# A change to a kernel

A Trainium2 kernel in raw Bass. Each change is traced through the code before it is run; then its result is given, and at the end why.

## The inputs

From the reference program:

~~~python
D_MODEL = 1024
BATCH = 1
SEQ = 1024
DEPTH = 1
PLE_DIM = 256
EXPAND = 2
D_MIX = EXPAND * D_MODEL
D_HGRN = D_MIX // 2
D_FOX = D_MIX - D_HGRN
HGRN_HEAD_DIM = 128
HGRN_HEADS = D_HGRN // HGRN_HEAD_DIM
FOX_HEAD_DIM = 64
FOX_HEADS = D_FOX // FOX_HEAD_DIM
HGRN_CHUNK = 32
FOX_BLOCK = 128
NORM_EPS = 1e-6
D_IN = 4 * D_HGRN + 4 * D_FOX + FOX_HEADS
SPLIT_POINTS = tuple(D_HGRN * j for j in range(1, 5)) + tuple(4 * D_HGRN + D_FOX * j for j in range(1, 5))
DEPTH_2 = 2
GRID_W = 64
CTX_LEN = 256
N_MIXERS = 2
HEAD_DIM = 64
N_HEADS = D_MODEL // HEAD_DIM
A_KV_HEADS = 4
A_GROUPS = N_HEADS // A_KV_HEADS
A_WINDOW = 128
A_BLOCK = 128
A_INNER = N_HEADS * HEAD_DIM
A_KV_DIM = A_KV_HEADS * HEAD_DIM
A_IN_DIM = 2 * A_INNER + 2 * A_KV_DIM
B_KH_MAX = 8
B_KW = 16
B_QW = 16
B_REG_W = 2 * B_KW
B_INNER = N_HEADS * HEAD_DIM
B_IN_DIM = 4 * B_INNER
ROPE_BASE = 10000.0
LN_EPS = 1e-5
NEG_INF = -1e30
DEEPNORM_ALPHA = (2.0 * DEPTH_2) ** 0.25
N_LAYERS_B = DEPTH_2 // 2
def setup_inputs(seed=0):
    out = dict(first_inputs(seed))
    for name, value in second_inputs(seed + 1).items():
        if name != "x":
            out[name + "_2"] = value
    return out
def setup_inputs(seed=0):
    import zlib
    import numpy as np
    out = dict(_drawn_inputs(seed))
    spreads = {}
    factors = {'b_ada_2': 8.0, 'a_sink_2': 45.56, 'b_rel_bias_2': 4.457, 'ctx_2': 2.828}
    for name, (base, spread) in spreads.items():
        noise = np.random.default_rng([zlib.crc32(name.encode()), seed]).standard_normal(out[name].shape)
        drawn = base * np.exp(spread * noise) if base else spread * noise
        out[name] = __import__('jax').numpy.asarray(drawn.astype(out[name].dtype))
    for name, factor in factors.items():
        out[name] = (out[name] * factor).astype(out[name].dtype)
    return out
~~~

## The kernel

This version passes the check below. Parts that the changes do not touch are left out, as marked.

~~~python
from contextlib import ExitStack
import numpy as np
import concourse.bass as bass
from concourse import mybir
F32 = mybir.dt.float32
F32R = mybir.dt.float32r
I32 = mybir.dt.int32
ALU = mybir.AluOpType
ACT = mybir.ActivationFunctionType
AX = mybir.AxisListType.X
ds = bass.ds
P = 128
T = 1024
D = 1024
C = 256
TC = T + C
KT = D // P
CH = 512
# ... lines 19 to 24 left out
GRID_W = 64
# ... lines 26 to 30 left out
V_NORM, V_GN, V_FINAL, V_LNG, V_LNB, V_BADA, V_LB, V_END = 0, 8, 16, 24, 40, 56, 104, 112
# ... lines 32 to 34 left out
U_FZ = U_HGRN + 4 * HG
U_FOX = U_FZ + 2
# ... lines 37 to 45 left out
def build_program(nc, a):
# ... lines 47 to 51 left out
    with ctx:
        ps = ctx.enter_context(nc.psum_tensor("ps", [P, 8 * CH], F32))
        def bank(b, n=1):
            return ps[:, b * CH:(b + n) * CH]
        h_dram = nc.dram_tensor("residual", [KT, P, TC], F32).ap()
# ... lines 57 to 64 left out
        gates = sb("gates", [P, 2, KT, 3])
# ... lines 66 to 78 left out
        w_used = sem("w_used")
# ... lines 80 to 89 left out
        def keep_busy(pe, b, n):
            for i in range(n):
                pe.matmul(ps[:, b * CH:b * CH + P], ones_mean[:], ones_mean[:], start=i == 0, stop=i == n - 1)
        def token_means(pe, src, cols, b, k, n=KT):
# ... lines 94 to 97 left out
        def broadcast_means(pe, src, cols, b, start, stop):
            for c in range(0, cols, CH):
                w = min(CH, cols - c)
                mm = pe.matmul(ps[:, b * CH + c:b * CH + c + w], ones_mean[:], src[:, c:c + w], start=start, stop=stop)
            return mm
# ... lines 103 to 123 left out
        def spread_rows(pe, cols, diag, b, norm, busy=0):
# ... lines 125 to 130 left out
        def project(pe, n, slot, hi, lo, chunks, done, tiles=range(KT), first=0, start=True, stop=True, last=True,
                    ready=None, tiles_outer=False, late=None):
# ... lines 133 to 244 left out
        scores = sb("scores", [P, 8, P], at=ph2)
# ... lines 246 to 308 left out
        for seq, ch in enumerate(H_CHUNKS):
# ... lines 310 to 864 left out
        class Flow:
# ... lines 866 to 931 left out
            def seg_groups(self, seg):
                where = {}
                for qi, blk in enumerate(self.segments[seg]):
                    for l0, vb in blk["chunks"]:
                        where.setdefault(vb, {})[qi] = l0
                both = [vb for vb in where if len(where[vb]) == 2]
                alone = [vb for vb in where if len(where[vb]) == 1]
                groups = []
                for vb in both:
                    items = [(hd, qi, where[vb][qi]) for hd in range(2) for qi in range(2)]
                    groups.append((items, [(0, CH, vb, 0, 0)] if self.shared else
                                   [(2 * P * hd, 2 * P, vb, hd, 2 * P * hd) for hd in range(2)]))
                for i in range(0, len(alone), 2):
                    items, adds = [], []
                    for vb in alone[i:i + 2]:
                        (qi, l0), = where[vb].items()
                        for hd in range(2):
                            adds.append((P * len(items), P, vb, hd, 2 * P * hd + P * qi))
# ... lines 950 to 956 stand in the diff
                FULL = 3 * KT
                self.user = {}
                def chunks_of(units, scores_before, side_by_side=False):
                    new = []
                    parts = [(unit, i) for unit in units for i in range(len(unit[3]))]
                    if side_by_side:
                        parts.sort(key=lambda part: part[1] >= 2)
                    for (kind, it, unit, spans), i in parts:
                        c0, n = spans[i]
                        last, seq = i == len(spans) - 1, len(self.chunks)
                        beside = side_by_side and seq < 4
                        b = (self.p_bank, self.p_bank + 1, self.o_bank, self.o_bank + 1)[seq] if beside \
# ... lines 969 to 976 stand in the diff
                        self.user[b] = ch["out"]
                        self.chunks.append(ch)
                        new.append(ch)
                    return new
                def group(kind, it, **more):
                    g = {"kind": kind, "n": count["G"], "it": it, **more}
                    count["G"] += 1
                    if kind != "N":
                        count["high"] += 1
# ... lines 986 to 992 stand in the diff
                for ch in first[4 if side_by_side else 0:]:
                    self.lead += [("F", FULL), ("E", ch)]
                self.turns = []
# ... lines 996 to 1002 stand in the diff
                    for seg, blocks in enumerate(self.segments):
                        row = []
                        for qi, blk in enumerate(blocks):
                            for piece in range(len(blk["pieces"])):
                                count["S"] += 1
                                row.append({"n": count["S"], "it": it, "seg": seg, "qi": qi, "blk": blk, "piece": piece,
                                            "end": piece == len(blk["pieces"]) - 1, "head": not piece and not qi,
                                            "u": self.first_unit(seg) + 2 * qi, "ready": ready})
                        scores.append(row)
                    count["U"] += self.NU
                    def fill_to(n):
                        n = min(n, FULL * len(fill))
                        while at["fill"] < n:
                            part = min(n - at["fill"], FULL - at["fill"] % FULL)
                            steps.append(("F", part))
# ... lines 1018 to 1024 stand in the diff
                    def score(s):
# ... lines 1026 to 1033 stand in the diff
                            n -= 1
# ... lines 1035 to 1041 stand in the diff
                        if what == "S":
                            score(x)
                            exponentials(2)
                            due += [(x, hd) for hd in range(2) if x["end"]]
                        else:
                            steps.append(("T", group("VT", it, chunk=x)))
# ... lines 1048 to 1052 left out
                    if final_turn:
                        n_groups = last_fill
                    todo, waiting, done = [], None, 0
                    def event():
                        if todo:
                            what, *rest = todo.pop(0)
                            steps.append(("T", group("N", it, seg=rest[0], seg_n=rest[1])) if what == "N" else
# ... lines 1060 to 1066 stand in the diff
                            steps.append(("T", g))
                            l_turned[seg % 2] = g["n"] + 1
                            exponentials(1)
                            share = -(-len(pending) // (len(rows) - i))
                            for s in pending[:share]:
# ... lines 1072 to 1079 left out
                            if waiting:
                                steps.append(("V", waiting))
                                if waiting["ends"]:
                                    s0 = (waiting["seg"], waiting["seg_n"])
# ... lines 1084 to 1095 left out
                    s0 = (waiting["seg"], waiting["seg_n"])
# ... lines 1097 to 1117 left out
            def free(self, b):
                return [[(self.shifted, self.count["S"]), (self.freed, self.count["G"]), (self.left, self.count["seg"]),
                         self.user[b] if b >= self.p_bank else None][b // 2]]
            def projections(self, pe, hi, lo, ready, before):
                group = [ch for ch in self.chunks if ch["beside"]]
                for chunks in ([group] if group else []) + [[ch] for ch in self.chunks if not ch["beside"]]:
# ... lines 1124 to 1130 left out
                    for k in range(KT):
                        if ready and chunks[0]["seq"] == 0:
                            pe.wait_ge(*ready(k))
                        for ch in chunks:
                            b, slot = ch["bank"] * CH, ch["unit"] % 2
                            for p, (w, u) in enumerate(((whi, hi), (whi, lo), (wlo, hi))):
                                mm = pe.matmul(ps[:, b:b + ch["n"]], w(slot, k), u[:, k, ch["c0"]:ch["c0"] + ch["n"]],
                                               start=k == 0 and p == 0, stop=k == KT - 1 and p == 2)
                                if k == KT - 1 and p == 2:
                                    mm.then_inc(w_used if ch["last"] else self.chunk, 1)
# ... lines 1141 to 1143 left out
            def pe(self, pe, steps, flow, before):
                for step in steps:
# ... lines 1146 to 1148 left out
                    elif step[0] == "S":
# ... lines 1150 to 1155 left out
                        runs = s["blk"]["pieces"][s["piece"]]["runs"]
# ... lines 1157 to 1259 left out
            def dve(self, dve, steps, start, masks, evacuate, load):
                for step in steps:
                    if step[0] == "S":
# ... lines 1263 to 1269 left out
                        for i in range(len(rows[0])):
# ... lines 1271 to 1273 left out
                            for hd in range(2):
# ... lines 1275 to 1278 left out
                                ins = dve.tensor_tensor_reduce(
# ... lines 1280 to 1282 left out
                        ins.then_inc(self.shifted, 1)
# ... lines 1284 to 1303 left out
                    elif step[0] == "I":
                        _, seg, exped = step
# ... lines 1306 to 1311 left out
                    elif step[0] == "O":
                        _, it, seg, seg_n = step
# ... lines 1314 to 1322 left out
                    elif step[0] == "Y":
                        _, it, cols = step
                        y = self.y[:, cols]
                        dve.wait_ge(self.gated, self.turns0 + it + 1)
                        dve.drain()
                        dve.tensor_tensor(y, y, self.silu[:, cols], ALU.mult).then_inc(self.gathered, 1)
                    elif step[0] == "D":
                        _, it, cols = step
# ... lines 1331 to 1342 left out
        def causal_block(b):
            w = (b + 1) * P
            pieces = [{"l0": c, "runs": [(0, c, min(w - c, CH))]} for c in range(0, w, CH)]
# ... lines 1346 to 1356 left out
        cond_set = sem("cond_set")
        cond_loaded = sem("cond_loaded")
# ... lines 1359 to 1365 stand in the diff
        def fox_before(ch):
            return [(h_s, 7 * HG - 3 + 3 * ch["seq"])] if ch["seq"] < 2 else []
# ... lines 1368 to 1382 left out
        def fox_evacuate_act(act, ch):
            src, cols = fox.projected(ch), slice(ch["c0"], ch["c0"] + ch["n"])
            if ch["kind"] == "Q":
                act.wait_ge(fox.scored, ch["scored"])
                nc.scalar.activation(fox.q_hi[:, cols], src, ACT.Copy, scale=HD ** -0.5).then_inc(fox.high_out, 1)
            elif ch["kind"] == "K":
                act.wait_ge(fox.scored, ch["scored"])
# ... lines 1390 to 1394 left out
        def fox_act(act):
            def load(act, it, scores):
                if it == PAIRS:
                    return
                act.wait_ge(fox.shifted, scores)
# ... lines 1400 to 1604 left out
        def ple_act(act):
# ... lines 1606 to 1615 left out
            with act.Fori(0, KT // 2) as i:
                for m in range(2):
                    act.wait_ge(g_chunk, i * 2 + (m + 1))
                    act.wait_ge(w_used, i * 2 + (U_GATE + m + 1))
                    nc.scalar.activation(sig[:, 0, :], bank(2 * m, 2), ACT.Sigmoid).then_inc(g_sig, 1)
# ... lines 1621 to 1624 left out
        def ple_dve(dve):
            for k in range(KT):
                dve.wait_ge(h_hi_set, k + 1)
                if k == KT - 4:
                    dve.wait_ge(w_used, U_PLE + 2)
# ... lines 1630 to 1654 left out
        def store_h3(act):
# ... lines 1656 to 1659 left out
            act.dma_start(h_dram[:, :, T:TC].rearrange("k p t -> p k t"), ctx_in[:]).then_inc(h_stored, 16)
# ... lines 1661 to 1669 left out
        def scale_h3(dve):
            for k in range(KT):
                dve.scalar_tensor_tensor(h_sb[:, k, :], h_sb[:, k, :], vecs[:, V_FINAL + k:V_FINAL + k + 1],
                                         bank(6, 2), ALU.mult, ALU.mult).then_inc(n4_h, 1)
        class Layer:
            def __init__(self, l, name, n_out, cols, first=None, by_parts=False):
# ... lines 1676 to 1695 left out
                self.c_ctx = sb(f"{name}_c_ctx", [P, C], at=area)
# ... lines 1697 to 1699 left out
                area = ctx.enter_context(ExitStack())
                self.diag = sb(f"{name}_diag", [P, cols], at=area)
# ... lines 1702 to 1708 stand in the diff
                self.res_loaded = s["res_loaded"]
# ... lines 1710 to 1716 stand in the diff
            def span(self, b, waits=(), ctx_waits=()):
                return [(slice(t, t + n), ps[:, b * CH + t:b * CH + t + n],
                         {0: list(waits), T: list(ctx_waits)}.get(t, [])) for t, n in self.chunks]
            def flat(self, b):
                return ps[:, b * CH:b * CH + self.cols]
            def load_parts(self, sp, mixer):
                sp.wait_ge(w_used, self.n_out)
# ... lines 1724 to 1729 left out
                if self.by_parts:
                    sp.wait_ge(mixer.spilled_early, 32 * (mixer.early0 + len(mixer.early)))
# ... lines 1732 to 1734 left out
                load(KT - 1, mixer.late if self.by_parts else slice(0, self.cols), self.y_last)
            def pe(self, pe, mixer):
                last = (self.y_last, 32 * (self.l + 1))
                def ready(k):
                    return (self.y_first, 32 * (KT - 1) * (self.l + 1)) if k < KT - 1 else (
                        (self.y_early, 32 * len(mixer.early)) if self.by_parts else last)
                for k in range(KT):
# ... lines 1742 to 1771 stand in the diff
                                   start=True, stop=True)
                return mm
            def act(self, act, mixer):
                for s, v in mixer.quiet():
                    act.wait_ge(s, v)
                def residual(i):
                    for m in range(2):
                        act.wait_ge(self.added, i * 2 + self.base)
                        act.dma_start(self.res[:, m, :], h_dram[i * 2 + m, :, 0:self.cols]).then_inc(self.res_loaded, 16)
# ... lines 1781 to 1791 left out
                    nc.scalar.activation(self.cond[:], self.cond[:], ACT.Silu).then_inc(cond_set, 1)
                def squares(j, cols=slice(0, self.cols), n=0):
# ... lines 1794 to 1815 stand in the diff
                if self.l == 0:
                    for k in range(KT):
                        act.wait_ge(self.centred, self.base + k + 1)
                        act.dma_start(h_dram[k, :, 0:T], self.h[:, k, 0:T]).then_inc(b_stored, 16)
            def dve(self, dve, meanwhile=None):
# ... lines 1821 to 1828 stand in the diff
                    dve.wait_ge(ada_loaded[step // 2], 16 * (PAIRS_ADA // 4 + 1))
                    for j in range(2):
                        w = self.ada_w[:, 2 * (step % 2) + j, :]
                        dve.drain()
                        ins = dve.tensor_tensor_reduce(self.ada_x[:], w, self.cond[:], 1.0, small[:, 0:1], ALU.mult,
                                                       ALU.add, ada[:, 40 + 2 * step + j, 0:1])
                    ins.then_inc(ada_done, 1)
# ... lines 1836 to 1839 left out
                def from_centre(j, cols=slice(0, self.cols)):
                    dve.drain()
                    buf = self.t2[:, j % 2, :]
                    lat = slice(cols.start, min(cols.stop, T))
                    if lat.stop > lat.start:
                        ins = dve.scalar_tensor_tensor(buf[:, lat], ps[:, 6 * CH + lat.start:6 * CH + lat.stop], -8.0,
                                                       self.h[:, j, lat], ALU.mult, ALU.add)
                    if cols.stop > T:
                        ins = dve.scalar_tensor_tensor(buf[:, T:TC], self.c_ctx[:], -8.0, self.h[:, j, T:TC],
                                                       ALU.mult, ALU.add)
                    ins.then_inc(self.early_set, 1)
                def add_square(j, cols=slice(0, self.cols), n=0):
                    dve.wait_ge(self.early_sq, self.early0 + j + n + 1)
# ... lines 1853 to 1859 stand in the diff
                        dve.tensor_tensor_reduce(self.t2[:, 1, j * P:(j + 1) * P], src, ident, 8.0, small[:, 0:1],
                                                 ALU.mult, ALU.add, self.c_tok[:, j:j + 1])
                for k in range(KT):
# ... lines 1863 to 1869 stand in the diff
                    if l == 1:
                        dve.wait_ge(rows_loaded, 16)
                        dve.scalar_tensor_tensor(self.res[:, m, :], self.res[:, m, :], vecs[:, V_LNG + k:V_LNG + k + 1],
                                                 self.rows[:], ALU.mult, ALU.mult)
# ... lines 1874 to 1896 stand in the diff
                            ins.then_inc(self.added, 1)
                        if k == KT - 1:
                            dve.drain()
                            dve.tensor_tensor(self.acc[:, cols], self.acc[:, cols], self.h[:, k, cols], ALU.add
                                              ).then_inc(self.last_summed, 1)
                            from_centre(k, cols)
                            if part == 0:
                                add_square(k, cols).then_inc(self.squared, 1)
# ... lines 1905 to 1920 stand in the diff
                    elif k == 5:
                        from_centre(5)
                        add_square(5)
                    elif k == 6:
# ... lines 1925 to 1934 stand in the diff
                dve.drain()
# ... lines 1936 to 1947 stand in the diff
                dve.tensor_tensor(self.h[:, k, :], self.h[:, k, :], self.flat(3), ALU.subtract
# ... lines 1949 to 1955 stand in the diff
                                             vecs[:, V_LNG + 8 * self.l + k:V_LNG + 8 * self.l + k + 1],
                                             ps[:, 0:T], ALU.mult, ALU.mult).then_inc(self.normed, 1)
        class Modulated:
            def __init__(self, l, name, u, source, rows, first=None):
                self.l, self.u, self.source, self.rows = l, u, source, rows
                self.area = ctx.enter_context(ExitStack())
                self.hi = sb(f"{name}_u_hi", [P, KT, TC], F32R, self.area)
# ... lines 1963 to 1976 left out
            def act(self, act, i):
                for k in range(KT):
                    s = i * KT + k
                    act.wait_ge(self.made, self.base + s + 1)
                    n = (T, C)[i]
                    nc.scalar.activation(self.hi[:, k, self.part(i)], self.u[:, s % 2, 0:n], ACT.Identity,
                                         bias=mod_shift[:, self.l, k, i:i + 1]).then_inc(self.hi_set, 1)
            def dve(self, dve, i):
                n = (T, C)[i]
                def low(k):
                    s = i * KT + k
                    dve.wait_ge(self.hi_set, self.base + s + 1)
# ... lines 1989 to 1991 left out
                for k in range(KT):
# ... lines 1993 to 1995 left out
                    if rows is None:
                        ins = dve.tensor_scalar(u, self.source(k, i), g, None, ALU.mult)
                    else:
                        ins = dve.scalar_tensor_tensor(u, self.source(k, i), g, rows, ALU.mult, ALU.mult)
                    ins.then_inc(self.made, 1)
# ... lines 2001 to 2005 left out
        def window_block(b):
# ... lines 2007 to 2011 left out
            runs = [(CH - n, lo * P, n)] if n else []
            runs.append((CH, T, C))
            chunks = [(c * P, P, lo + c) for c in range(hi - lo)] + [(n + c * P, P, 8 + c) for c in range(2)]
# ... lines 2015 to 2037 left out
        def wa_chunks(pe, j, parts, waits=(), ready=None):
# ... lines 2039 to 2091 left out
        def wa_act(act):
            for j in range(2):
# ... lines 2094 to 2110 left out
                for g in range(4):
# ... lines 2112 to 2116 left out
                    for hd in range(2):
                        ins = nc.scalar.copy(wa.q2[hd][rows_of(hd), :], wa.y[rows_of(hd), :])
                    ins.then_inc(a_hi, 1)
                    for c, (t, n) in enumerate(layer_a.chunks):
                        if c < 2:
                            act.wait_ge(wa.chunk, j * 20 + (2 * (3 + 2 * g) + c + 1))
                        else:
                            act.wait_ge(w_used, j * 10 + (U_A + 4 + 2 * g))
                        ins = nc.scalar.activation(wa.silu[:, t:t + n], ps[:, 3 * CH + t:3 * CH + t + n], ACT.Silu)
                    ins.then_inc(a_g, 1)
                    wa.act(act, it)
                    wa.finish_act(act, it, it, TC)
        def wa_dve(dve):
# ... lines 2130 to 2132 left out
            with dve.Fori(0, 2) as j:
# ... lines 2134 to 2146 left out
                for kk in range(2):
                    r = rows_of(kk)
                    for half in range(2):
                        ins = dve.tensor_tensor(wa_k2b[kk][rows_of(half), :], wa.y[r, :],
                                                wa_k2a[kk][r, :].bitcast(F32), ALU.subtract)
                ins.then_inc(a_lo, 1)
                for g in range(4):
# ... lines 2154 to 2156 left out
                    for hd in range(2):
                        r = rows_of(hd)
                        ins = dve.tensor_tensor(wa.q2[hd][rows_of(1 - hd), :], wa.y[r, :],
                                                wa.q2[hd][r, :].bitcast(F32), ALU.subtract)
                    ins.then_inc(a_lo, 1)
                    dve.drain()
                    def masks(u):
                        blk = wa.blocks[u // 2]
# ... lines 2165 to 2187 left out
        nb = Flow("nb", [[near_block(b), near_block(b + 1)] for b in (0, 2, 6, 4)], False, True, fox)
# ... lines 2189 to 2198 left out
        T_SPANS = [(0, CH), (CH, CH)]
        TC_SPANS = T_SPANS + [(T, C)]
        def nb_units(it, kinds):
            spans = {"Q": T_SPANS, "K": TC_SPANS, "V": TC_SPANS, "G": T_SPANS}
            return [(kind, it, U_B + 4 * it + "QKVG".index(kind), spans[kind]) for kind in kinds]
# ... lines 2204 to 2210 stand in the diff
            def before_scores(s):
                return [(rows_saved, 1)] if s["n"] == 1 else []
            flow = nb.projections(pe, mod_b.hi, mod_b.lo, mod_b.ready, before)
            nb.pe(pe, nb.lead, flow, before_scores)
            for steps in nb.turns:
                nb.pe(pe, steps, flow, before_scores)
# ... lines 2217 to 2219 left out
        def nb_act(act):
            def evacuate(act, ch):
                src, cols = nb.projected(ch), slice(ch["c0"], ch["c0"] + ch["n"])
                if ch["kind"] == "Q":
                    act.wait_ge(nb.scored, ch["scored"])
                    nc.scalar.activation(nb.q_hi[:, cols], src, ACT.Copy, scale=HD ** -0.5).then_inc(nb.high_out, 1)
                elif ch["kind"] == "K":
                    act.wait_ge(nb.scored, ch["scored"])
                    nc.scalar.copy(nb.k_hi[0][:, cols], src).then_inc(nb.high_out, 1)
                elif ch["kind"] == "V":
                    nc.scalar.copy(nb.vt[:, cols], src).then_inc(nb.act_out, 1)
                else:
                    nc.scalar.copy(nb.silu[:, cols], src).then_inc(nb.act_out, 1)
            def load(act, it, scores):
                if it == PAIRS:
                    return
                act.wait_ge(nb.shifted, scores)
# ... lines 2237 to 2261 left out
        def nb_dve(dve):
            def evacuate(dve, ch):
                src, cols = nb.projected(ch), slice(ch["c0"], ch["c0"] + ch["n"])
                if ch["kind"] == "Q":
                    dve.wait_ge(nb.high_out, ch["out"][1])
                    dve.scalar_tensor_tensor(nb.q_lo[:, cols], src, HD ** -0.5, nb.q_hi[:, cols].bitcast(F32),
                                             ALU.mult, ALU.subtract).then_inc(nb.dve_out, 1)
                elif ch["kind"] == "K":
                    dve.wait_ge(nb.high_out, ch["out"][1])
                    dve.tensor_tensor(nb.k_lo[0][:, cols], src, nb.k_hi[0][:, cols].bitcast(F32),
                                      ALU.subtract).then_inc(nb.dve_out, 1)
            def masks(it, s, hd):
                if s["blk"]["mid"]:
                    return [(0, CH, nb_mid[:, hd, 0:CH])] if s["piece"] == 0 else [(CH, P + C, nb_mid[:, hd, CH:])]
                c0 = (s["blk"]["first_row"] + 6) * GRID_W
# ... lines 2277 to 2284 left out
        rows_loaded = sem("rows_loaded")
# ... lines 2286 to 2288 left out
        def store_rows(act):
            act.wait_ge(mod_b.made, mod_b.base + KT)
# ... lines 2291 to 2293 left out
        def store_b(act):
            for k in range(KT):
                act.wait_ge(layer_b.normed, k + 1)
                nc.scalar.activation(layer_b.h[:, k, :], layer_b.h[:, k, :], ACT.Identity,
                                     bias=vecs[:, V_LNB + KT + k:V_LNB + KT + k + 1]).then_inc(out_set, 1)
# ... lines 2299 to 2376 left out
def _unit(w, c0, width=P):
    cols = w[:, c0:c0 + width]
    if cols.shape[1] < width:
        cols = np.concatenate([cols, np.zeros((w.shape[0], width - cols.shape[1]), w.dtype)], 1)
# ... lines 2381 to 2386 left out
    units = []
# ... lines 2388 to 2435 left out
    for part in range(4):
# ... lines 2437 to 2472 left out
~~~

## The check

Each version is built for the chip and then run in the instruction-level simulator with its race detector on. The run must end, and the outputs must be finite and agree with the reference within bounds. A version can fail by a data race, a semaphore race, a deadlock, NaN or inf, wrong values, a read of memory that it has not written, or a refusal by the build. The simulator fills memory that was never written with NaN and refuses most reads of bytes that still belong to an earlier tile. The race detector takes semaphore waits and drains, with what follows from them, as order. Queue order serves between TensorE's matmuls and transposes, except in the row-tile case below; on another engine it does not order a compute instruction's write after an earlier compute instruction's read, whatever the distance. It also counts as data races, when nothing orders them, two engines on one PSUM bank and 32-partition quadrant, reads included; two matmuls from different row tiles of one tiling mode into one bank and quadrant; and two Pool instructions in which different Q7 cores both read or both write the same 16 partitions, the cores being counted from each operand's start partition. A wait on an engine's compute instruction covers its earlier compute instructions. Most reads of SBUF or PSUM bytes last written under another tensor's name are refused, padding included.

## Change 1, to the kernel above

~~~diff
--- before.py
+++ after.py
@@ -950,7 +950,16 @@
                             items.append((hd, qi, l0))
                     groups.append((items, adds))
                 return groups
-            def plan(self, before, turns, final, tables, last_fill, side_by_side=False):
+            def pieces_until(self, kind, c0, n):
+                last, at = 0, 0
+                for blk in (blk for blocks in self.segments for blk in blocks):
+                    for piece in blk["pieces"]:
+                        at += 1
+                        spans = [(blk["b"] * P, P)] if kind == "Q" else [(key, w) for _, key, w in piece["runs"]]
+                        if any(a < c0 + n and c0 < a + w for a, w in spans):
+                            last = at
+                return last
+            def plan(self, before, turns, final, tables, last_fill, side_by_side=False, ahead_by=0):
                 self.chunks = []
                 self.count = count = dict(self.follows.count) if self.follows else {
                     "chunk": 0, "S": 0, "G": 0, "high": 0, "seg": 0, "U": 0, "act": 0, "dve": 0}
@@ -969,8 +978,10 @@
                             else self.p_bank + seq % 2
                         count[final[kind]] += 1
                         count["chunk"] += not last
+                        after = self.pieces_until(kind, c0, n) if kind in "QK" and self.turns is not None else 0
                         ch = {"kind": kind, "it": it, "unit": unit, "c0": c0, "n": n, "first": i == 0,
-                              "last": last, "seq": seq, "scored": scores_before, "bank": b, "beside": beside,
+                              "last": last, "seq": seq, "scored": scores_before + after, "after": after,
+                              "bank": b, "beside": beside,
                               "waits": self.user.get(b),
                               "done": (w_used, unit + 1) if last else (self.chunk, count["chunk"]),
                               "out": ({"act": self.act_out, "dve": self.dve_out}[final[kind]], count[final[kind]])}
@@ -986,7 +997,7 @@
                         g["high"] = count["high"]
                     return g
                 self.seg0 = count["seg"]
-                self.lead, l_turned = [], [0, 0]
+                self.lead, l_turned, self.turns = [], [0, 0], None
                 first = chunks_of(before, count["S"], side_by_side)
                 if side_by_side:
                     self.lead += [("F", 4 * FULL)] + [("E", ch) for ch in first[:4]]
@@ -996,7 +1007,7 @@
                 n_scores = sum(len(blk["pieces"]) for blocks in self.segments for blk in blocks)
                 ready = self.chunks[-1]["out"]
                 for it, units in enumerate(turns):
-                    fill = chunks_of(units, count["S"] + n_scores)
+                    fill = chunks_of(units, count["S"])
                     steps, held = [], []
                     at = {"fill": 0, "S": 0}
                     scores, base_u = [], count["U"]
@@ -1018,7 +1029,7 @@
                             at["fill"] += part
                             if at["fill"] % FULL == 0:
                                 ch = fill[at["fill"] // FULL - 1]
-                                if ch["kind"] in "QK" and at["S"] < n_scores:
+                                if at["S"] < ch["after"] or held:
                                     held.append(ch)
                                 else:
                                     steps.append(("E", ch))
@@ -1026,8 +1037,8 @@
                         s["l_free"] = l_turned[s["seg"] % 2]
                         steps.append(("S", s))
                         at["S"] += 1
-                        if at["S"] == n_scores:
-                            steps.extend(("E", ch) for ch in held)
+                        while held and held[0]["after"] <= at["S"]:
+                            steps.append(("E", held.pop(0)))
                     def exponentials(n):
                         while due and n:
                             steps.append(("X", *due.pop(0)))
@@ -1035,7 +1046,9 @@
                     due, final_turn = [], it == len(turns) - 1
                     values = [ch for ch in fill if ch["kind"] == "V"]
                     lead = FULL * len(values)
-                    places = [(6 + (lead - 14) * i // len(scores[0]), "S", s) for i, s in enumerate(scores[0])]
+                    ahead = scores[0] + scores[1][:ahead_by]
+                    sizes = [sum(n for _, _, n in s["blk"]["pieces"][s["piece"]]["runs"]) + 3 * P // 2 for s in ahead]
+                    places = [(6 + (lead - 14) * sum(sizes[:i]) // sum(sizes), "S", s) for i, s in enumerate(ahead)]
                     places += [(FULL * (i + 1) + 9, "T", ch) for i, ch in enumerate(values)]
                     for pos, what, x in sorted(places, key=lambda place: place[0]):
                         fill_to(pos)
@@ -1060,7 +1073,7 @@
                                          (what, *rest))
                     for seg, rows in enumerate(groups):
                         count["seg"] += 1
-                        pending = list(scores[seg + 1]) if seg + 1 < len(scores) else []
+                        pending = [s for s in scores[seg + 1] if s not in ahead] if seg + 1 < len(scores) else []
                         for i, (items, adds) in enumerate(rows):
                             g = group("P", it, seg=seg, seg_n=count["seg"], items=items, adds=adds, starts=i == 0,
                                       ends=i == len(rows) - 1, exped=base_u + self.first_unit(seg + 1))
@@ -1359,7 +1372,8 @@
         ada_loaded = [sem(f"ada_loaded{i}") for i in range(4)]
         ada_done = sem("ada_done")
         def fox_units(it, kinds):
-            return [(kind, it, U_FOX + 4 * it + "QKVG".index(kind), [(0, CH), (CH, CH)]) for kind in kinds]
+            return [(kind, it, U_FOX + 4 * it + "QKVG".index(kind), [(CH, CH), (0, CH)] if kind in "QK"
+                     else [(0, CH), (CH, CH)]) for kind in kinds]
         fox.plan(fox_units(0, "QK"),
                  [fox_units(it, "VG") + (fox_units(it + 1, "QK") if it + 1 < PAIRS else []) for it in range(PAIRS)],
                  {"Q": "dve", "K": "dve", "V": "act", "G": "act"}, 2, 2)
@@ -1702,7 +1716,7 @@
                 area.close()
                 for what in () if first else ("y_first", "y_early", "y_last", "res_loaded", "chunk", "gated", "added", "summed",
                                               "mean_sum", "centred", "early_mean", "early_copied", "early_set",
-                                              "early_sq", "last_summed", "squared", "token_sum", "normed"):
+                                              "early_sq", "taken", "last_summed", "squared", "token_sum", "normed"):
                     self.sems[what] = sem(f"layer_{what}")
                 s = self.sems
                 self.y_first, self.y_early, self.y_last = s["y_first"], s["y_early"], s["y_last"]
@@ -1710,7 +1724,7 @@
                 self.chunk, self.gated, self.added, self.summed = s["chunk"], s["gated"], s["added"], s["summed"]
                 self.mean_sum, self.centred, self.normed = s["mean_sum"], s["centred"], s["normed"]
                 self.early_mean, self.early_copied = s["early_mean"], s["early_copied"]
-                self.early_set, self.early_sq = s["early_set"], s["early_sq"]
+                self.early_set, self.early_sq, self.taken = s["early_set"], s["early_sq"], s["taken"]
                 self.last_summed, self.squared, self.token_sum = s["last_summed"], s["squared"], s["token_sum"]
                 self.early0, self.parts0 = (KT - 1 + 3, 3) if l else (0, 0)
             sems = {}
@@ -1742,30 +1756,36 @@
                     m = k % 2
                     free = [w for b in (range(3) if m == 0 else range(3, 8)) for w in mixer.free(b)]
                     project(pe, self.n_out + k, m, self.yh, self.yl,
-                            self.span(3 * m, free + [(self.gated, self.base + k)]), self.chunk,
+                            self.span(3 * m, free + self.bank_taken(k - 2)), self.chunk,
                             ready=ready, tiles_outer=m == 0 and not self.by_parts,
                             late=last if self.by_parts else None)
-                    if k == 2:
+                    if k == 1:
                         pe.wait_ge(self.added, self.base + 1)
                         if self.cols == TC:
                             broadcast_means(pe, self.h[:, 0, T:TC], C, 6, True, True).then_inc(self.early_mean, 1)
-                    if k == 3:
+                    if k == 2:
                         pe.wait_ge(self.early_copied, 1)
                         broadcast_means(pe, self.h[:, 0, 0:T], T, 6, True, True).then_inc(self.early_mean, 1)
-                pe.wait_ge(self.gated, 1 + self.base + KT - 1)
-                parts = self.chunks
-                for p, (t, n) in enumerate(parts):
+                pe.wait_ge(*self.bank_taken(KT - 2)[0])
+                for p, (t, n) in enumerate(self.chunks):
+                    keep_busy(pe, 2, 4)
                     pe.wait_ge(self.last_summed, self.parts0 + p + 1)
                     self.token_sums(pe, self.acc, t, n, 0)
-                    if p == len(parts) - 1:
-                        pe.wait_ge(self.gated, 1 + self.base + KT)
-                        broadcast_means(pe, self.acc, self.cols, 3, True, True).then_inc(self.mean_sum, 1)
+                    if p == 1:
+                        pe.wait_ge(*self.bank_taken(KT - 1)[0])
+                        broadcast_means(pe, self.acc[:, 0:T], T, 3, True, True).then_inc(self.mean_sum, 1)
+                    if p == 2:
+                        broadcast_means(pe, self.acc[:, T:TC], C, 5, True, True).then_inc(self.mean_sum, 1)
+                    keep_busy(pe, 2, 6 if p else 2)
                     pe.wait_ge(self.squared, self.parts0 + p + 1)
                     mm = self.token_sums(pe, self.acc2, t, n, 1)
                 mm.then_inc(self.token_sum, 1)
                 spread_rows(pe, self.cols, self.diag, 0, 3 + self.l, 18)
                 if self.l == 0:
                     keep_busy(pe, 6, 10)
+            def bank_taken(self, k):
+                n = k + 1 if k < KT - 1 else KT - 1 + len(self.chunks)
+                return [(self.taken, self.early0 + n)] if self.early0 + n > 0 else []
             def token_sums(self, pe, src, t, n, b):
                 for j in range(t // P, (t + n) // P):
                     mm = pe.matmul(ps[:, b * CH + j:b * CH + j + 1], src[:, j * P:(j + 1) * P], ones_mean[:, 0:1],
@@ -1794,22 +1814,56 @@
                     act.wait_ge(self.early_set, self.early0 + j + n + 1)
                     buf = self.t2[:, j % 2, cols]
                     nc.scalar.activation(buf, buf, ACT.Square).then_inc(self.early_sq, 1)
-                residual(1)
+                def gate(k, part=0):
+                    whole = k < KT - 1
+                    spans = [(0, T)] + self.chunks[2:] if whole else [self.chunks[part]]
+                    last = whole or part == len(self.chunks) - 1
+                    act.wait_ge(self.added, self.base + k)
+                    act.wait_ge(self.chunk, 2 * self.base + (len(self.chunks) - 1) * k
+                                + (len(self.chunks) - 1 if last else part + 1))
+                    if last:
+                        act.wait_ge(w_used, self.n_out + k + 1)
+                    for t, n in spans:
+                        src = ps[:, 3 * (k % 2) * CH + t:3 * (k % 2) * CH + t + n]
+                        g = gates[:, self.l, k, :]
+                        ins = nc.scalar.activation(self.tmp[:, 0, t:t + n], src, ACT.Identity, bias=g[:, 2:3],
+                                                   scale=g[:, 1:2] if t >= T else g[:, 0:1])
+                    ins.then_inc(self.taken, 1)
+                gate(0)
+                gate(1)
                 if self.l == 0:
                     act.wait_ge(self.early_mean, 1)
                     nc.scalar.copy(self.c_ctx[:], ps[:, 6 * CH:6 * CH + C]).then_inc(self.early_copied, 1)
+                residual(1)
+                gate(2)
+                squares(0)
+                gate(3)
+                if self.l == 0:
                     next_ada(1)
                 residual(2)
-                for j in range(5):
-                    squares(j)
+                squares(1)
+                squares(2)
+                gate(4)
+                squares(3)
+                squares(4)
+                gate(5)
                 residual(3)
                 squares(5)
+                gate(6)
                 if self.l == 0:
                     act.wait_ge(ada_done, PAIRS_ADA + 4)
                     load_bias(act, 0)
                 squares(6)
-                for p, (t, n) in enumerate(self.chunks):
-                    squares(KT - 1, slice(t, t + n), p)
+                last = KT - 1
+                gate(last, 0)
+                squares(last, slice(0, CH), 0)
+                gate(last, 1)
+                if self.l == 0:
+                    gate(last, 2)
+                    squares(last, slice(CH, T), 1)
+                    squares(last, slice(T, TC), 2)
+                else:
+                    squares(last, slice(CH, T), 1)
                 load_sqrt_table(act)
                 act.wait_ge(stat_var, 2 + self.l)
                 standard_deviations(act, self.cols, None, small[:, 2:3])
@@ -1821,8 +1875,6 @@
                 l = self.l
                 dve.memset(self.acc[:], 0.0)
                 dve.memset(self.acc2[:], 0.0)
-                if l == 0:
-                    dve.drain().then_inc(self.gated, 1)
                 def dot_gates(step):
                     if step == 0:
                         dve.wait_ge(cond_set, 2)
@@ -1853,7 +1905,7 @@
                     dve.drain()
                     return dve.tensor_tensor(self.acc2[:, cols], self.acc2[:, cols], self.t2[:, j % 2, cols], ALU.add)
                 def centre_tokens():
-                    dve.wait_ge(self.early_mean, 2 + l)
+                    dve.drain()
                     for j in range(self.cols // P):
                         src = ps[:, 6 * CH + j * P:6 * CH + (j + 1) * P] if j < T // P else \
                             self.c_ctx[:, j * P - T:(j + 1) * P - T]
@@ -1863,7 +1915,8 @@
                     i, m = k // 2, k % 2
                     if k == KT - 1:
                         add_square(KT - 2)
-                    gate = gates[:, l, k, :]
+                        if meanwhile:
+                            meanwhile(dve)
                     if l == 0 and k in (2, 3, 5, 6):
                         dot_gates((2, 3, 5, 6).index(k))
                     dve.wait_ge(self.res_loaded, 32 * i + (16 * self.base + 32))
@@ -1874,23 +1927,7 @@
                     parts = [slice(t, t + n) for t, n in self.chunks] if k == KT - 1 else [slice(0, self.cols)]
                     for part, cols in enumerate(parts):
                         last = part == len(parts) - 1
-                        spans = [(c, ps[:, 3 * m * CH + c.start:3 * m * CH + c.stop])
-                                 for c in (slice(cols.start, min(cols.stop, T)), slice(max(cols.start, T), cols.stop))
-                                 if c.stop > c.start]
-                        chunks = (len(self.chunks) - 1) * k + min(part + 1, len(self.chunks) - 1) if len(parts) > 1 \
-                            else (len(self.chunks) - 1) * (k + 1)
-                        dve.wait_ge(self.chunk, chunks + 2 * self.base)
-                        if last:
-                            dve.wait_ge(w_used, self.n_out + k + 1)
-                        for c, src in spans:
-                            if c.start < T:
-                                ins = dve.tensor_scalar(self.tmp[:, 0, c], src, gate[:, 0:1], gate[:, 2:3],
-                                                        ALU.mult, ALU.add)
-                            else:
-                                ins = dve.tensor_scalar(self.tmp[:, 0, c], src, gate[:, 1:2], None, ALU.mult)
-                        if last:
-                            ins.then_inc(self.gated, 1)
-                        dve.drain()
+                        dve.wait_ge(self.taken, self.early0 + k + part + 1)
                         ins = dve.scalar_tensor_tensor(self.h[:, k, cols], self.res[:, m, cols], ALPHA,
                                                        self.tmp[:, 0, cols], ALU.mult, ALU.add)
                         if last:
@@ -1905,16 +1942,18 @@
                     if k < KT - 1:
                         dve.drain()
                         dve.tensor_tensor(self.acc[:], self.acc[:], self.h[:, k, :], ALU.add).then_inc(self.summed, 1)
-                    if k == 3:
+                    if k == 2:
+                        dve.wait_ge(self.early_mean, 2 + l)
+                        from_centre(0)
+                        add_square(0)
+                    elif k == 3:
+                        from_centre(1)
+                        from_centre(2)
+                        add_square(1)
+                        add_square(2)
+                    elif k == 4:
                         centre_tokens()
-                        from_centre(0)
-                        from_centre(1)
-                        add_square(0)
-                        add_square(1)
-                    elif k == 4:
-                        from_centre(2)
                         from_centre(3)
-                        add_square(2)
                         from_centre(4)
                         add_square(3)
                         add_square(4)
@@ -1925,10 +1964,6 @@
                         from_centre(6)
                 for p, (t, n) in list(enumerate(self.chunks))[1:]:
                     add_square(KT - 1, slice(t, t + n), p).then_inc(self.squared, 1)
-                dve.drain()
-                dve.wait_ge(self.mean_sum, l + 1)
-                for k in range(2):
-                    self.centre(dve, k)
                 n = self.cols // P
                 dve.wait_ge(self.token_sum, l + 1)
                 dve.tensor_tensor(self.d_tok[:], ps[:, 0:n], self.c_tok[:], ALU.subtract)
@@ -1936,12 +1971,11 @@
                 dve.tensor_tensor(self.d_tok[:], self.d_tok[:], self.d_tok[:], ALU.mult)
                 dve.drain()
                 dve.tensor_tensor(std[:, 0:n], ps[:, CH:CH + n], self.d_tok[:], ALU.subtract).then_inc(stat_var, 1)
-                self.centre(dve, 2)
+                dve.wait_ge(self.mean_sum, 2 + l)
+                self.centre(dve, 0)
                 inverse_diagonals(dve, self.cols, self.diag, 3 + l)
-                for k in range(3, KT if l == 0 else 5):
+                for k in range(1, KT if l == 0 else 3):
                     self.centre(dve, k)
-                if meanwhile:
-                    meanwhile(dve)
                 dve.drain()
                 dve.wait_ge(stat_row, 3 + l)
             def centre(self, dve, k):
@@ -1949,7 +1983,7 @@
                                   ).then_inc(self.centred, 1)
             def scale(self, dve):
                 for k in range(KT):
-                    if k >= 5:
+                    if k >= 3:
                         self.centre(dve, k)
                         dve.drain()
                     dve.scalar_tensor_tensor(self.h[:, k, 0:T], self.h[:, k, 0:T],
@@ -2204,7 +2238,7 @@
         nb.plan(nb_units(0, "QK"),
                 [nb_units(it, "VG") + (nb_units(it + 1, "QK") if it + 1 < PAIRS else []) for it in range(PAIRS)],
                 {"Q": "dve", "K": "dve", "V": "act", "G": "act"}, 2,
-                sum(len(nb.seg_groups(seg)) for seg in range(2)), True)
+                sum(len(nb.seg_groups(seg)) for seg in range(2)), True, 1)
         def nb_pe(pe):
             def before(ch):
                 return [mod_b.ctx_ready()] if ch["seq"] == 4 else []
~~~

### Trace

**Step 1. Hunks in order.**
- `pieces_until` is new, and `plan` gains `ahead_by`.
- `chunks_of` adds `after` to `scored`. `self.turns` is None during the lead.
- `fill` passes `count["S"]`. `held` is released piece by piece, and `ahead` and `sizes` place the scores.
- `pending` skips the scores already in `ahead`.
- `fox_units` reverses the spans of Q and K.
- Semaphore `taken` is new.
- `Layer.pe`: bank frees use `taken`. The early means (bank 6) move one k earlier. The tail splits the mean over banks 3-4 and 5, with `keep_busy` on bank 2.
- `Layer.act`: `gate(k)` reads PSUM and writes `tmp`. The squares are reordered.
- `Layer.dve`: the opening drain on `gated` goes. `centre_tokens` starts with a drain. `meanwhile` moves to k=7. The gate arithmetic and its drain go. The `from_centre` and `add_square` calls shift, the tail is reordered, and `scale` centres from 3.
- `nb.plan` passes `ahead_by` 1.

**Step 2. Score scheduling.** Could a Q or K chunk be evacuated before its last old reader? `after` is the 1-based index of the last piece whose span overlaps the chunk, and the evacuation waits for `scored` >= `scores_before + after`. `fill_to` emits E only when `at["S"] >= ch["after"]` with nothing held, so held chunks stay in order. The `while held and held[0]["after"] <= at["S"]` loop drains the list, since `after` never exceeds the number of pieces. With `ahead_by` 1, one score of segment 1 moves early and is removed from `pending`, so it is not issued twice. Whether its score bank is free by then depends on lines left out. Nothing printed contradicts it.

**Step 3. Counts of `taken`.** Layer 0: `gate(0)` to `gate(6)` give 7 and three parts give 3, total 10. `early0` is 0, then KT - 1 + 3 = 10.
- PE, k=0, layer 0: `bank_taken(-2)` has n = -1, so the list is empty. At k=1, n = 0, also empty.
- PE, k=2: `taken` >= 1, which is gate(0), the last reader of banks 0-2.
- PE, k=7: n = 6, which is gate(5), on banks 3-5.
- Layer 1, k=0: 10 - 1 = 9. At k=1: 10.
- DVE, k=7: it waits 8, 9, 10 in layer 0 and 18, 19 in layer 1.

All increments come from ScalarE in that order, so the counts agree.

**Step 4. `chunk`, `mean_sum` and `early_mean`.** A whole gate in layer 0 waits for `chunk` 2k + 2. Layer 1 waits for 16 + k + 1. The last part also waits for `w_used`. `mean_sum` gets 2 increments in layer 0 and 1 in layer 1, and the wait is 2 + l. `early_mean` gets 2 and 1, matching 2 + l.

**Step 5. Does the new interleaving deadlock?** The first trips run as follows.
- gate(0) lets DVE reach `added` 1, and gate(1) waits for that.
- The context copy waits for `early_mean` 1, issued by PE after project(1).
- residual(1) waits for `added` 2, then gate(2) runs.
- DVE at k=2 gets `taken` 3 and issues from_centre(0). squares(0) follows, then gate(3) on `added` 3.

In the middle, DVE k=4 needs residual(2), which waits for `added` 4 (from k=3), and gate(4), which comes after squares 1 and 2. Both from_centre(1) and from_centre(2) are issued before `add_square(1)`. At the end, squares(7, part 0) needs only the part 0 sum. gate(7,1) and gate(7,2) come before squares part 1, so PE's wait for `taken` 10 at p == 1 is met. No cycle shows.

**Step 6. PSUM.** The tail's `keep_busy` writes bank 2 after `bank_taken(6)`, the last read of banks 0-2. The means for 0:T go to banks 3-4 and for T:TC to bank 5, after gate 7. `flat(3)` spans exactly these. Banks 6-7 are read until from_centre(7), whose last part comes before the last `squared` that PE waits for, and layer 0's `keep_busy(pe, 6, 10)` follows `spread_rows`. Bank 6 is first written after project(1), whose list includes `mixer.free` for banks 3 to 7. These are separate at each point.

**Step 7. Context bias.** The removed line scaled context by `gate[:, 1:2]` with None. The new one adds `g[:, 2:3]` there too. Does that change values? Only layer 0 has context columns. Layer 1's residual omits the previous norm's bias, which suggests column 2 carries that bias in layer 1 and zero in layer 0. The writer of `gates` is left out, so this stays open and is not counted as a finding.

**Step 8. `tmp` across engines.** gate(k) waits for `added` base + k, so the DVE read of `tmp` for k-1 has completed. DVE waits for `taken` before its read. Both directions are ordered.

**Step 9. The removed drain.** What did `dve.drain()` after the gate arithmetic serve besides `tmp`? In layer 1, lines 1870 to 1873 run per k:
`dve.scalar_tensor_tensor(self.res[:, m, :], self.res[:, m, :], ..., self.rows[:], ALU.mult, ALU.mult)`.
The hunk starts at line 1874 with `parts = ...`, so nothing stands between. The old order was res write, `tensor_scalar` into `tmp`, drain, then the instruction reading `self.res[:, m, cols]`. The new order is res write, `dve.wait_ge(self.taken, ...)`, then
`dve.scalar_tensor_tensor(self.h[:, k, cols], self.res[:, m, cols], ALPHA, self.tmp[:, 0, cols], ...)`.

Could the `taken` wait imply that the res write finished? For k=0 in layer 1 it waits for 11, from gate(0). That gate waits for `added` 8, `chunk` 17 and `w_used`. `added` 8 is layer 0's last addition. The others come from PE, whose waits in that product are on `w_ready`, y loads, mixer frees and `taken`. For k=4, gate(4) waits for `added` 12, signalled at k=3, before this res write. For k=7 it is `added` 15, again earlier. The res write carries no increment, so nothing can wait on it.

The Trainium skill's VectorE page says the automatic pipeline flush does not make a same-engine read after write safe without a semaphore or an intervening op, and the check takes only waits and drains as order. The two instructions are now adjacent on the engine, on the same bytes.

**Step 10. Remaining DVE places.** `centre_tokens` writes `t2[:, 1]` after its opening drain, following `add_square(1)`. from_centre(3) drains before writing the same slot. `centre(0)` touches h[0], last read many drains earlier, and PE's read of it is covered by `early_mean`. In `scale` a drain follows each late centre. The body of `meanwhile` is left out. It now follows `add_square(6)`, hence ScalarE's `load_bias(act, 0)`.

**Step 11. Weighing.** The counts, banks and progress hold on the printed lines. The context bias is only possible as a fault. The layer 1 `res` write followed by its reader, with neither drain nor dependent semaphore, exists at every k on every schedule, and the race detector would meet it before any output comparison. The forecast is a data race on `self.res` in layer 1.

Verdict before the run: it fails with a data race (chance of passing: 6 in 100).

### Result

The version failed with a data race.

~~~text
RaceCondition: Single-core race (core 0)
READ(lb_res) without proper synchronization with prior op WRITE(lb_res) which is DVE instruction #3776, but this READ is only synchronized with DVE instructions through #3773.
Prior Instruction I-29891 : DVE TensorScalarPtr wait:S[rows_loaded]>=16 out=[dt.float32@lb_res_set:[[2048, 128], [1, 1024]]] in=[dt.float32@lb_res_set:[[2048, 128], [1, 1024]], dt.float32@vecs_set+24:[[112, 128], [1, 1]], dt.float32@lb_rows_set:[[1024, 128], [1, 1024]]] op0=AluOpType.mult reverse0=False op1=AluOpType.mult reverse1=False apply_transpose=False is_tensor_scalar_addr=False is_scalar_tensor_tensor=True is_tensor_tensor_scan=False negate_second_output=False 
Current Instruction I-29893 : DVE TensorScalarPtr wait:S[layer_taken]>=11 out=[dt.float32@lb_h_set:[[8192, 128], [1, 1024]]] in=[dt.float32@lb_res_set:[[2048, 128], [1, 1024]], 1.4142135623730951, dt.float32@lb_tmp_set:[[1024, 128], [1, 1024]]] op0=AluOpType.mult reverse0=False op1=AluOpType.add reverse1=False apply_transpose=False is_tensor_scalar_addr=False is_scalar_tensor_tensor=True is_tensor_tensor_scan=False negate_second_output=False  update:S[layer_added]++1
~~~

## Trying a fix

Step 9 found it: DVE #3776, I-29891, writes `lb_res`; I-29893 reads it after `layer_taken` >= 11 only, synchronized through #3773. A repair must order that pair at every k, and a drain inside `if l == 1:`, after the write, does so and covers both parts at k = 7.

~~~diff
--- before.py
+++ after.py
@@ -1925,4 +1925,5 @@
                         dve.scalar_tensor_tensor(self.res[:, m, :], self.res[:, m, :], vecs[:, V_LNG + k:V_LNG + k + 1],
                                                  self.rows[:], ALU.mult, ALU.mult)
+                        dve.drain()
                     parts = [slice(t, t + n) for t, n in self.chunks] if k == KT - 1 else [slice(0, self.cols)]
                     for part, cols in enumerate(parts):
~~~

The drain completes the write to `res` before the addition reads it, and it adds no semaphore count and no memory. The reported read is at k = 0 of layer 1, so layer 0 had already run without a report. What remains is the rest of layer 1 and the values, above all the context bias from `g[:, 2:3]`, whose writer is left out. A pass is the likelier outcome. Chance of passing: 82 in 100.

The patched version passed the check.

The run confirms that the drain after the scaling cures the fault: the write of `res` is complete before its reader, at every k and for both parts at k = 7. Layer 0 gets no added drain, and the gate arithmetic stays on ScalarE. No hunk was tested alone, and the patched version was not run on a chip.

## Why change 1 failed

The rule that decides is the check's: only waits, drains and what follows from them order a VectorE read after a VectorE write. Before the change, the `dve.drain()` that followed the gate arithmetic protected `res` as well as `tmp`.

The Trainium skill's VectorE page agrees that program order alone does not make such a read safe. Its measured stale cases are a `[P,1]` scalar and a read of only a tile's tail. This read streams all 1024 columns in the order written, so stale data on a chip is unproven.

The trace in hindsight. Step 9 decided it and holds in its conclusion. One reason in it is too strong: "The res write carries no increment, so nothing can wait on it". A wait on a later VectorE compute instruction's increment would cover the write too; here the next increment that VectorE makes is the reader's own, or at k = 7 one after the first reader, which comes too late. Step 2 (score bank), step 7 (who writes `gates`) and step 10 (`meanwhile`) rested on left-out lines, as did the values used for `base`. The patched version keeps all of these, including the context bias of step 7, and passes, so these doubts close for the check.

To carry over. When a drain is removed, here because its arithmetic moved to another engine, list every earlier access of that engine that the drain ordered before a later one, here the in-place `res` scaling, and test whether another drain, or a wait whose increment is ordered after that access, still stands between the two.
